# A change to a kernel

A Trainium2 kernel in Tile. Each change is traced through the code before it is run; then its result is given, and at the end why.

## The inputs

From the reference program:

~~~python
D_MODEL = 2048
BATCH = 1
SEQ = 256
DEPTH = 2
GRID_W = 64
EPS = 1e-6
ROPE_THETA = 10000.0
MIX_HALF = D_MODEL // 2
GLA_DV = 128
GLA_DK = GLA_DV // 2
GLA_HEADS = MIX_HALF // GLA_DV
GLA_LOWRANK = 16
GLA_TAU = 16.0
GLA_CHUNK = 64
NA_DH = 128
NA_HEADS = MIX_HALF // NA_DH
NA_KH = 8
NA_KW = 16
SSD_INNER = MIX_HALF
SSD_HEADDIM = 64
SSD_HEADS = SSD_INNER // SSD_HEADDIM
SSD_GROUPS = 2
SSD_STATE = 128
SSD_CONV = 5
SSD_CHUNK = 128
SSD_CONV_DIM = SSD_INNER + 2 * SSD_GROUPS * SSD_STATE
SWA_DH = 128
SWA_HEADS = MIX_HALF // SWA_DH
SWA_KV_HEADS = SWA_HEADS // 4
SWA_WINDOW = 128
SWA_BLOCK = 128
FFN_HIDDEN = -(-8 * D_MODEL // (3 * 256)) * 256
N_EVEN = (DEPTH + 1) // 2
N_ODD = DEPTH // 2
EVEN_SPLITS = (GLA_HEADS * GLA_DK, GLA_HEADS * GLA_DK, GLA_HEADS * GLA_DV, GLA_HEADS * GLA_DV,
               2 * GLA_LOWRANK, NA_HEADS * NA_DH, NA_HEADS * NA_DH, NA_HEADS * NA_DH)
EVEN_IN = sum(EVEN_SPLITS)
EVEN_MIX = GLA_HEADS * GLA_DV + NA_HEADS * NA_DH
def setup_inputs(seed: int = 0) -> dict:
    key = jax.random.key(seed)
    ks = jax.random.split(key, 24)
    f32 = jnp.float32
    def nrm(k, shape, scale):
        return jax.random.normal(k, shape, f32) * scale
    ne, no = N_EVEN, N_ODD
    dt0 = jnp.exp(jax.random.uniform(ks[17], (no, 2, SSD_HEADS), f32,
                                     minval=math.log(1e-3), maxval=math.log(1e-1)))
    return {
        'x': nrm(ks[0], (BATCH, SEQ, D_MODEL), 1.0),
        'norm_gains': 1.0 + nrm(ks[1], (DEPTH, 4, D_MODEL), 0.05),
        'ffn_w_gate': nrm(ks[2], (DEPTH, D_MODEL, FFN_HIDDEN), D_MODEL ** -0.5),
        'ffn_w_up': nrm(ks[3], (DEPTH, D_MODEL, FFN_HIDDEN), D_MODEL ** -0.5),
        'ffn_w_down': nrm(ks[4], (DEPTH, FFN_HIDDEN, D_MODEL), FFN_HIDDEN ** -0.5),
        'even_w_in': nrm(ks[5], (ne, D_MODEL, EVEN_IN), D_MODEL ** -0.5),
        'even_w_out': nrm(ks[6], (ne, EVEN_MIX, D_MODEL), EVEN_MIX ** -0.5),
        'gla_w_decay': nrm(ks[7], (ne, 2, GLA_LOWRANK, GLA_HEADS * GLA_DK), GLA_LOWRANK ** -0.5),
        'gla_b_decay': nrm(ks[8], (ne, 2, GLA_HEADS * GLA_DK), 0.1),
        'gla_norm': 1.0 + nrm(ks[9], (ne, GLA_HEADS * GLA_DV), 0.05),
        'na_rpb': nrm(ks[10], (ne, NA_HEADS, 2 * NA_KH - 1, 2 * NA_KW - 1), 0.1),
        'odd_w_in': nrm(ks[11], (no, D_MODEL, ODD_IN), D_MODEL ** -0.5),
        'odd_w_out': nrm(ks[12], (no, ODD_MIX, D_MODEL), ODD_MIX ** -0.5),
        'ssd_conv_w': nrm(ks[13], (no, SSD_CONV, SSD_CONV_DIM), SSD_CONV ** -0.5),
        'ssd_conv_b': nrm(ks[14], (no, SSD_CONV_DIM), 0.02),
        'ssd_dt_bias': dt0 + jnp.log(-jnp.expm1(-dt0)),
        'ssd_a_log': jnp.log(jax.random.uniform(ks[15], (no, 2, SSD_HEADS), f32, minval=1.0, maxval=16.0)),
        'ssd_d': 1.0 + nrm(ks[16], (no, SSD_HEADS), 0.1),
        'ssd_norm': 1.0 + nrm(ks[18], (no, SSD_INNER), 0.05),
        'swa_sink': nrm(ks[19], (no, SWA_HEADS), 0.5),
    }
def setup_inputs(seed=0):
    import zlib
    import numpy as np
    out = dict(_drawn_inputs(seed))
    spreads = {}
    factors = {'ssd_conv_b': 3.598, 'swa_sink': 29.378}
    for name, (base, spread) in spreads.items():
        noise = np.random.default_rng([zlib.crc32(name.encode()), seed]).standard_normal(out[name].shape)
        drawn = base * np.exp(spread * noise) if base else spread * noise
        out[name] = __import__('jax').numpy.asarray(drawn.astype(out[name].dtype))
    for name, factor in factors.items():
        out[name] = (out[name] * factor).astype(out[name].dtype)
    return out
~~~

## The kernel

This version passes the check below. Parts that the changes do not touch are left out, as marked.

~~~python
from collections import deque
import numpy as np
import concourse.bass as bass
import concourse.tile as tile
from concourse import mybir
F32 = mybir.dt.float32
F32R = mybir.dt.float32r
U8 = mybir.dt.uint8
AF = mybir.ActivationFunctionType
ALU = mybir.AluOpType
AX = mybir.AxisListType
PSUM = bass.MemoryType.PSUM
P = 128
D = 2048
T = 256
# ... lines 16 to 19 left out
CH = 2048
# ... lines 21 to 25 left out
RPW = 64
PREP = 200
TLSIM = True
NORM = 400
RATE0, WIDTH0 = 1.0, 5
RATE1, WIDTH1 = .9, 7
NCHUNK = 306
NQUAD = 72
LHALF = (9, 10, 331, 332)
# ... lines 35 to 46 stand in the diff
    "cc": (("swm", (2, 256)), ("ropet", (2, 2, 128))),
    "cd": (("tri", (2, 128)), ("convw", (12, 5)), ("convb", (12,)), ("dtb", (1,)),
           ("alog", (1,)), ("dskip", (8,)), ("sink", (8,)), ("snT", (8,))),
}
def constants():
    i = np.arange(P)
    lv = np.zeros((P, len(LVLS) + 1, P), np.float32)
    for j, h in enumerate(LVLS):
        blk, half = i // (2 * h), (i // h) % 2
        lv[:, j] = (blk[:, None] == blk[None, :]) & (half[:, None] != half[None, :])
# ... lines 57 to 64 left out
    half = 64
    inv = (np.float32(10000.0) ** (-np.arange(half, dtype=np.float32) / np.float32(half))).astype(np.float32)
# ... lines 67 to 70 left out
    tri = np.zeros((P, 2, P), np.float32)
    tri[:, 0] = 0.25 * (i[None, :] >= i[:, None])
    tri[:, 1] = 0.25 * (i[None, :] <= i[:, None])
    return {"ident": np.eye(P, dtype=np.float32), "lv": lv, "nawin": nawin,
            "swm": swmask, "ropet": rope, "tri": tri}
class Trunk:
    def __init__(self, tc, dr, out, stage=99):
        self.tc, self.nc, self.dr, self.out, self.stage = tc, tc.nc, dr, out, stage
        self.plan = []
# ... lines 80 to 86 stand in the diff
        self.n = 0
        self.pinned = {}
# ... lines 89 to 95 stand in the diff
        return f"{s}_{self.n}"
    def slot(self, shape, dt=F32, nm="s4"):
        return self.s4.tile(shape, dt, tag="s4", name=self.nm(nm))
    def tmp(self, shape, dt=F32, nm="t2"):
        return self.t2.tile(shape, dt, tag="t2", name=self.nm(nm))
    def mtmp(self, shape, dt=F32, nm="t2m"):
        return self.t2m.tile(shape, dt, tag="t2m", name=self.nm(nm))
    def small(self, shape, nm="sm", tag="sm"):
        return self.smp.tile(shape, F32, tag=tag, name=self.nm(nm))
    def mx(self, shape=(P, 512), nm="mx"):
        return self.pmx.tile(list(shape), F32, tag="mx", name=self.nm(nm))
    def spawn(self, gen):
        self.bg.append(gen)
    def step(self):
        for g in self.bg[:self.width]:
            if next(g, self) is self:
                self.bg.remove(g)
    def tick(self, n=1.0):
        self.credit += n * self.rate
        while self.credit >= 1.0:
            self.credit -= 1.0
            self.step()
# ... lines 118 to 136 stand in the diff
            self.prep()
        n = 2 if kind == "A" else 8
        return [tuple(v.rearrange("p (k n) -> p k n", k=n) for v in self.ready.popleft()) for _ in range(2)]
    def prep(self):
        while len(self.early) < 4 and self.nraw < 2 * NCHUNK:
            self.load_half()
        if not self.early:
            return
        self.nready += 1
        f = self.lhalf if self.nready in LHALF else self.halves if self.nready > FINE else self.quarters
        self.ready.append(f(self.early.popleft()))
    def lhalf(self, src):
        nc = self.nc
        with self.tc.high_priority(offset=PREP):
            hi = self.whi.tile([P, 1024], F32R, tag="whi", name=self.nm("whi"))
            self.pin(nc.scalar.copy(hi, src))
# ... lines 153 to 158 stand in the diff
            hi = self.whi.tile([P, 1024], F32R, tag="whi", name=self.nm("whi"))
            lo = self.wlo.tile([P, 1024], F32R, tag="wlo", name=self.nm("wlo"))
# ... lines 161 to 174 stand in the diff
        while len(self.pending) > self.lag:
            self.pending.popleft()()
    def flush(self):
        while self.pending:
            self.pending.popleft()()
    def unit_a(self, chunks, xk, evac, loose=None):
        nc = self.nc
        last = len(chunks) - 1
        ps = {}
        def part(t, ci, w, kt0, half):
            if ci == 0 and half == 0:
                ps[t] = self.pacc.tile([P, 512], F32, tag="acc", name=self.nm("acc"))
            for k in (2 * half, 2 * half + 1):
                wh, wl = w[half]
                xh, xl = xk(kt0 + k, t)
                s, e = ci == 0 and k == 0, ci == last and k == 3
                self.pin(nc.tensor.matmul(ps[t], xh, wh[:, k % 2], start=s, stop=False))
                self.pin(nc.tensor.matmul(ps[t], xh, wl[:, k % 2], start=False, stop=False))
                self.pin(nc.tensor.matmul(ps[t], xl, wh[:, k % 2], start=False, stop=e))
# ... lines 194 to 199 stand in the diff
            w = self.chunk("A", name, idx, k0, n0)
            if self.tight and (loose is None or ci < loose):
                for half in range(2):
                    part(0, ci, w, kt0, half)
                    part(1, ci, w, kt0, half)
# ... lines 205 to 212 stand in the diff
    def unit_b2(self, name, n0, xt):
        nc = self.nc
        self.flush()
        w = self.chunk("B", name, 0, 0, n0)
        ps = self.pacc.tile([P, 2, T], F32, tag="acc", name=self.nm("acc2"))
        for kt in range(16):
            wh, wl = w[kt // 8]
            wide = lambda s, e: nc.tensor.matmul(ps, wh[:, kt % 8], self.joined(kt, xt), start=s, stop=e)
            if kt < 15:
                wide(kt == 0, False)
            nc.tensor.matmul(ps[:, 0], wl[:, kt % 8], xt[0][kt // 4][:, kt % 4, :], start=False, stop=False)
# ... lines 224 to 227 left out
        t = self.tmp([P, T], nm="half")
        nc.scalar.copy(t, ps[:, 1])
        nc.vector.tensor_add(t, ps[:, 0], t)
        return t
    def unit_l(self, name, n0, xt, out, row):
        nc = self.nc
        self.flush()
        w = self.chunk("L", name, 0, 0, n0)
        ps = self.pacc.tile([P, 2, T], F32, tag="acc", name=self.nm("accl"))
# ... lines 237 to 241 left out
        nc.scalar.copy(t[:, 0], ps[0:48, 1])
        nc.scalar.copy(t[:, 1], ps[64:112, 0])
# ... lines 244 to 246 left out
    def unit_b(self, name, idx, n0, xt, kind="B"):
        nc = self.nc
        self.flush()
        w = self.chunk(kind, name, idx, 0, n0)
        ps = self.pacc.tile([P, T], F32, tag="acc", name=self.nm("accb"))
        for kt in range(16):
            wh, wl = w[kt // 8]
            xh, xl = xt[0][kt // 4][:, kt % 4, :], xt[1][kt // 4][:, kt % 4, :]
            nc.tensor.matmul(ps, wh[:, kt % 8], xh, start=kt == 0, stop=False)
            nc.tensor.matmul(ps, wh[:, kt % 8], xl, start=False, stop=False)
            nc.tensor.matmul(ps, wl[:, kt % 8], xh, start=False, stop=kt == 15)
# ... lines 258 to 260 left out
    def new_xt(self, n=4, nm="xt"):
        return ([self.slot([P, 4, T], F32R, nm + "h") for _ in range(n)],
                [self.slot([P, 4, T], F32R, nm + "l") for _ in range(n)])
    @staticmethod
    def xk(xt):
        def f(kt, t):
            sl = slice(t * P, (t + 1) * P)
            return xt[0][kt // 4][:, kt % 4, sl], xt[1][kt // 4][:, kt % 4, sl]
        return f
    def split(self, ps, hi, lo, gcol=None, tmp=None):
        nc = self.nc
        if gcol is not None:
            t = (tmp or self.tmp)([P, 4, P], nm="gx")
            nc.vector.tensor_tensor(out=t, in0=ps, in1=gcol.unsqueeze(2).broadcast_to([P, 4, P]), op=ALU.mult)
            ps = t
        nc.scalar.copy(hi, ps)
        nc.vector.tensor_sub(lo, ps, hi.bitcast(F32))
    def pin(self, ins):
        eng = ins.ins.engine
        if str(eng).split(".")[-1] in self.pinning:
            if eng in self.pinned:
                self.tc.add_manual_dep(ins.ins, self.pinned[eng], mybir.DependencyInfo(
                    mybir.DependencyClass.NoSync, mybir.DependencyReason.DATA), reason="order")
            self.pinned[eng] = ins.ins.name
        return ins
    def transpose4(self, src):
        ps = self.mx([P, 4, P], "tp")
        for j in range(4):
            self.pin(self.nc.tensor.transpose(ps[:, j, :], src[:, j * P:(j + 1) * P], self.ident))
        return ps
    def rstd(self, ssp, n, dim, out, eps=EPS):
        nc = self.nc
        if n > 1:
            s = self.small([P, 1], "ss")
            nc.vector.reduce_sum(out=s, in_=ssp, axis=AX.X)
        else:
            s = ssp
        m = self.small([P, 1], "ms")
        nc.vector.tensor_scalar(out=m, in0=s, scalar1=1.0 / dim, scalar2=eps, op0=ALU.mult, op1=ALU.add)
        nc.gpsimd.tensor_tensor(out=out, in0=m, in1=self.mhalf, op=ALU.pow)
    def sumsq(self, src, acc, scale=1.0):
        j = self.junk.tile([P, 512], mybir.dt.bfloat16, tag="junk", name=self.nm("sq"))
        return self.nc.scalar.activation(j, src, AF.Square, scale=scale, accum_out=acc)
    def begin_norm(self, li, gi):
        nc = self.nc
        xt = ([None] * 4, [None] * 4, [None] * 4)
# ... lines 307 to 312 stand in the diff
                xt[0][j], xt[1][j] = xt[2][j][:, 0], xt[2][j][:, 1]
            if j == 0:
                ssp[t] = self.small([P, 4], "nss", "nss")
                rs[t] = self.keep.tile([P, 1], F32, tag="nrs", bufs=4, name=self.nm("nrs"))
            sl = slice(t * P, (t + 1) * P)
            hi, lo = xt[0][j][:, :, sl], xt[1][j][:, :, sl]
            with self.tc.high_priority(offset=NORM):
# ... lines 320 to 344 stand in the diff
        row = self.keep.tile([P, T], F32, tag="rstdB", bufs=1, name=self.nm("rstdB"))
        ps = self.mx([P, T], "rb")
        for t in range(2):
            dg = self.tmp([P, P], nm="dg")
            nc.vector.tensor_scalar(out=dg, in0=self.ident, scalar1=rs[t], scalar2=None, op0=ALU.mult)
            nc.tensor.matmul(ps[:, t * P:(t + 1) * P], self.ones[:, 0:P], dg, start=True, stop=True)
        nc.vector.tensor_copy(row, ps)
        return row
    def post(self, li, gi, nseg, after, f=None, before=None):
        nc = self.nc
        given = f is not None
        f = f or [[None, None], [None, None]]
        gb = [None] * 4
        ssp = [self.small([P, 4], "pss", "pss") for _ in range(2)]
        rs = [self.small([P, 1], "prs", "prs") for _ in range(2)]
        prod = [[None] * 4, [None] * 4]
        state = {"si": 0}
        def reload():
            self.x = [[None, None], [None, None]]
            for t in range(2):
                for j in range(2):
                    self.load_x(t, j, nc.gpsimd)
        def seg(mk, xk):
            si = state["si"]
            state["si"] += 1
            last = si == nseg - 1
            if last:
                if before is None:
                    reload()
                for n in range(4):
                    gb[n] = self.mtmp([P, 512], nm="gb")
                    self.tc.keep_in_program_order(nc.gpsimd.dma_start(
                        out=gb[n], in_=self.dr["norm_gains"][li, gi, n * 512:(n + 1) * 512].partition_broadcast(P)))
            def add(t, ps, n, pin=False):
                if f[t][n // 2] is None:
                    f[t][n // 2] = self.slot([P, 1024], nm="f")
                d = f[t][n // 2][:, (n % 2) * 512:(n % 2) * 512 + 512]
                if si == 0 and not given:
                    nc.scalar.copy(d, ps)
                else:
                    i = nc.vector.tensor_add(d, d, ps)
                    if pin:
                        self.pin(i)
                return d
            live = {}
            def run(prog):
                for c in prog.split():
                    if c == "p":
                        self.prep()
                        continue
                    if c == "q":
                        self.pending.popleft()()
                        continue
                    t, j = int(c[0].islower()), int(c[1])
                    if c[0] not in "Xx":
                        if live[t, j] is not None:
                            next(live[t, j], None)
                        continue
                    s2 = slice((j % 2) * 512, (j % 2) * 512 + 512)
                    xs, d = self.x[t][j // 2][:, s2], prod[t][j]
                    with self.tc.high_priority(offset=NORM):
                        self.pin(nc.vector.scalar_tensor_tensor(out=xs, in0=d, scalar=rs[t], in1=xs,
                                                                op0=ALU.mult, op1=ALU.add))
                        live[t, j] = after(t, j, xs)
            for n in range(4):
                def evac(t, ps, n=n):
                    if not last:
                        return add(t, ps, n)
                    if n == 3 and t == 0:
                        self.prep()
                        self.pinning = ("PE", "DVE")
                    with self.tc.high_priority(offset=NORM):
                        d = add(t, ps, n, n == 3)
                        self.sumsq(d, ssp[t][:, n:n + 1], D ** -0.5)
                        if n == 2:
                            nc.vector.reduce_sum(out=rs[t], in_=ssp[t][:, 0:3], axis=AX.X)
                            nc.vector.tensor_scalar_add(rs[t], rs[t], EPS)
                        if n == 3:
                            nc.scalar.activation(ssp[t][:, 3:4], ssp[t][:, 3:4], AF.Identity, bias=rs[t])
                            nc.gpsimd.tensor_tensor(out=rs[t], in0=ssp[t][:, 3:4], in1=self.mhalf, op=ALU.pow)
                        p = prod[t][n] = d if n < 3 else self.tmp([P, 512], nm="pg")
                        i = (nc.gpsimd if n < 2 - t else nc.vector).tensor_mul(out=p, in0=d, in1=gb[n])
                        if n == 3:
                            self.pin(i)
                    if n == 3 and t == 0:
                        self.pinning = ("PE",)
                        self.pending.popleft()()
                        self.pending.popleft()()
                        self.pinning = ("PE", "DVE")
                if before is not None:
# ... lines 435 to 437 left out
                if last and n == 2:
                    self.pinned = {}
                    self.pinning = ("PE",)
                self.unit_a(mk(n), xk, evac, len(mk(n)) - 1 if n == 1 else None)
            if last:
                run(PROG[0])
                assert not self.pending
                def end():
                    run(PROG[2])
                    self.pinning = ()
                self.pending.extend((lambda: run(PROG[1]), lambda: None, end, lambda: None))
        return seg
    def ffn(self, li, norm, after):
        nc = self.nc
        xt, rs, _ = norm
        xk = self.xk(xt)
        def gate_up(b, take):
# ... lines 455 to 458 left out
            def ev_up(t, ps):
                h = self.tmp([P, 512], nm="h")
                nc.vector.scalar_tensor_tensor(out=h, in0=ps, scalar=rs[t], in1=sg[t], op0=ALU.mult, op1=ALU.mult)
                take(t, self.transpose4(h))
            self.unit_a([("ffn_w_gate", li, 512 * c, 512 * b, 4 * c) for c in range(4)], xk, ev_gate)
            self.unit_a([("ffn_w_up", li, 512 * c, 512 * b, 4 * c) for c in range(4)], xk, ev_up)
        f = [[self.slot([P, 1024], nm="f") for _ in range(2)] for _ in range(2)] + [self.slot([P, 1024], nm="fu")]
        self.rate, self.width = 1.0, 1
        for pi, pair in enumerate(PAIRS):
            self.squeue.extend((li, b, n) for p in COLS[pi] for b, n in (
# ... lines 469 to 522 left out
    def combos(self, h, whole):
# ... lines 524 to 529 left out
        def part(key, src):
            hi, lo = out[key]
# ... lines 532 to 538 left out
        put("t1", d)
        e = self.tmp([P, 4, P], nm="sd")
        nc.vector.tensor_sub(e, d, h[0, 0])
        put("t2", e)
# ... lines 543 to 547 left out
        put("t3", k)
# ... lines 549 to 552 left out
    def quads(self, li, pair, cols, ops, f, first):
        nc = self.nc
        for _ in range(SETTLE):
            yield
        for p in cols:
            n0, n1 = 2 * p, 2 * p + 1
            raw = {}
            def add(dst, src):
                with self.tc.high_priority(offset=PREP):
                    for a, b in zip(dst, src):
# ... lines 563 to 565 left out
            def form(key):
                if key == "t1":
                    add(r(0, n0), r(0, n1))
                if key == "t2":
                    add(r(0, n0), r(1, n1))
                    add(r(0, n1), r(1, n1))
                if key == "t4":
                    add(r(0, n0), r(1, n0))
                return {"b11": r(0, n0), "t1": r(0, n0), "t2": r(0, n0), "b22": r(1, n1) if key == "b22" else None,
                        "t3": r(0, n1), "b21": r(1, n0) if key == "b21" else None, "t4": r(0, n0)}[key]
            order = ("b11", "t1", "t2", "b22", "t3", "b21", "t4")
            ready = deque()
            def prep():
                for key in order:
                    w = form(key)
                    for i in range(2):
                        ready.append(self.halves(w[i]))
                        if i == 1 and key in ("b22", "t3", "t4"):
                            self.sload()
                        if key == "t4" and i == 0:
                            self.sload()
                        yield
            ahead = prep()
# ... lines 589 to 591 left out
            into = {"b11": ((c(0, n0), 1, True), (u, 1, True)), "t1": ((c(0, n1), 1, True), (c(1, n1), 1, True)),
                    "t2": ((u, 1, False),), "b22": ((c(0, n1), 1, False),),
                    "t3": ((c(1, n0), 1, True), (c(1, n1), -1, False)),
                    "b21": ((c(0, n0), 1, False),), "t4": ((c(1, n0), 1, False),)}
            for _ in range(AHEAD):
                next(ahead, None)
            for key in order:
                ps = self.mx([P, 512], "sq")
                x = ops[key]
                for i in range(2):
                    next(ahead, None)
                    wh, wl = (v.rearrange("p (k n) -> p k n", k=2) for v in ready.popleft())
                    for k in range(2):
                        s, e = i == 0 and k == 0, i == 1 and k == 1
                        xh, xl = x[0][:, 2 * i + k], x[1][:, 2 * i + k]
                        nc.tensor.matmul(ps, xh, wh[:, k], start=s, stop=False)
                        nc.tensor.matmul(ps, xh, wl[:, k], start=False, stop=False)
                        nc.tensor.matmul(ps, xl, wh[:, k], start=False, stop=e)
                    if i == 0:
                        yield
                for d, sign, new in into[key]:
                    if first and new:
                        nc.scalar.copy(d, ps)
# ... lines 615 to 617 left out
    def load_x(self, t, j, eng, half=None):
        if not half:
            self.x[t][j] = self.slot([P, 1024], nm="x")
        a, b = (0, 1024) if half is None else (512 * half, 512 * half + 512)
        with self.tc.high_priority():
            self.tc.keep_in_program_order(eng.dma_start(
                out=self.x[t][j][:, a:b], in_=self.xsrc[t][:, j * 1024 + a:j * 1024 + b]))
    def load_const(self, key, eng):
        parts = CONST_PARTS[key]
        n = sum(int(np.prod(p[1])) for p in parts)
        k = self.const.tile([P, n], F32, name=key) if key == "ca" else self.slot([P, n], nm=key)
        self.tc.keep_in_program_order(eng.dma_start(out=k, in_=self.dr[key]))
        c = 0
        for name, shape in parts:
# ... lines 632 to 636 left out
            elif len(shape) == 3:
                v = v.rearrange("p (a b c) -> p a b c", a=shape[0], b=shape[1])
            setattr(self, name, v)
    def setup(self, ctx):
        nc, tc, dr = self.nc, self.tc, self.dr
# ... lines 642 to 645 left out
        self.raw = pool("raw", 5)
        self.whi = pool("whi", 7)
        self.wlo = pool("wlo", 7)
        self.s4 = pool("s4", 18)
        self.s8 = pool("s8", 4)
        self.t2 = pool("t2", 4)
        self.t2m = pool("t2m", 6)
        self.junk = pool("junk", 1)
        self.pacc = pool("pacc", 4, space=PSUM)
        self.pmx = pool("pmx", 4, space=PSUM)
        self.dram = pool("dram", 1, space=bass.MemoryType.DRAM)
        self.xsrc = [self.dr["x"][t * P:(t + 1) * P] for t in range(2)]
        self.mhalf = self.const.tile([P, 1], F32, name="mhalf")
# ... lines 659 to 675 stand in the diff
        nc = self.nc
        if c is None:
            nc.vector.tensor_mul(out, ps, row)
        else:
            nc.vector.scalar_tensor_tensor(out=out, in0=ps, scalar=c, in1=row, op0=ALU.mult, op1=ALU.mult)
    def nat_unit(self, name, n0, key, silu2=False):
        rs, nc = self.in_rs, self.nc
        dst = []
        def evac(t, ps):
            if t == 0:
                dst.append(self.slot([P, 2, 512], nm=key))
            o = dst[0][:, t]
            nc.scalar.activation(o, ps, AF.Copy, scale=rs[t])
            if silu2:
                th = self.tmp([P, 512], nm="th")
                nc.scalar.activation(th, o, AF.Tanh, scale=0.5)
                nc.vector.scalar_tensor_tensor(out=o, in0=th, scalar=1.0, in1=o, op0=ALU.add, op1=ALU.mult)
            if t == 1:
                self.have[key] = dst[0]
        self.unit_a([(name, 0, 512 * c, n0, 4 * c) for c in range(4)], self.xk(self.in_xt), evac)
    def need(self, *keys):
        while any(k not in self.have for k in keys):
            yield
    def out_seg(self, seg, name, mix, ks, keys):
        self.until(lambda: all(k in self.have for k in keys))
        seg(lambda n: [(name, 0, 512 * q, 512 * n, 4 * q) for q in ks], self.xk(mix))
# ... lines 702 to 704 left out
    def even_mixers(self, norm, after):
        nc = self.nc
        self.have = {}
        self.in_xt, self.in_rs, _ = norm
# ... lines 709 to 718 left out
        nc.gpsimd.dma_start(out=lv, in_=self.dr["lv"])
# ... lines 720 to 724 left out
        for half in range(2):
            self.spawn(self.gla(half, lrT, mix))
        for half in range(2):
            t = self.slot([P, 2, 2, T], nm="gqk")
            for j in range(2):
                c0 = (2 * half + j) * P
                self.mul_row(t[:, 1, j], self.unit_b2(w, 512 + c0, xt), row)
                self.mul_row(t[:, 0, j], self.unit_b2(w, c0, xt), row, 0.125)
            self.have[f"qk{half}"] = t
# ... lines 734 to 753 left out
    def gla(self, half, lrT, mix):
        b = yield from self.gla_decay(half, lrT)
        yield from self.need(f"qk{half}")
        at, cr = yield from self.gla_attn(half, self.have[f"qk{half}"], b)
        yield from self.need(f"gv{half}", f"sg{half}")
        yield from self.gla_out(half, at, cr, self.have[f"gv{half}"], self.have[f"sg{half}"], mix)
        self.have[f"gla{half}"] = True
    def gla_decay(self, half, lrT):
# ... lines 762 to 764 left out
        for d in range(2):
            ps = self.mx([P, 2, T], "gz")
            for j in range(2):
                hp = 2 * half + j
                r = slice(32 * d, 32 * d + 16)
# ... lines 770 to 780 left out
        nc.vector.tensor_tensor_scan(b[:, 0], self.restart, m[:, 0], 0.0, ALU.mult, ALU.add)
        nc.vector.tensor_tensor_scan(b[:, 1][:, ::-1], self.restart, m[:, 1][:, ::-1], 0.0, ALU.mult, ALU.add)
        yield
        return b
    def gla_scores(self, e):
        res = [self.mx([P, 2, 2, P], "gs") for _ in range(2)]
        for tt in range(2):
            for j in range(2):
                c = j * T + tt * P
                for i in range(2):
                    r = slice(64 * i, 64 * i + 64)
# ... lines 792 to 799 left out
    def gla_attn(self, half, qk, b):
        nc = self.nc
        qkf = qk.rearrange("p a j t -> p a (j t)")
        at = self.slot([P, 2, 4, P], nm="gat")
# ... lines 804 to 829 left out
        for i, ps in enumerate(self.gla_scores(e)):
# ... lines 831 to 882 left out
    def na_head(self, u, h, nq, nk, mix):
# ... lines 884 to 886 left out
        src = bass.AP(tensor=rp.tensor, offset=rp.offset + 5 * RPW + 16 + 15 - (P - 1),
                      ap=[[1, P], [RPW, 6], [1, GRID]])
        self.tc.keep_in_program_order(nc.gpsimd.dma_start(out=b, in_=src))
# ... lines 890 to 906 left out
        ps = self.mx([P, 2, T], "as")
        sc = self.mtmp([P, 2, T], nm="sc")
        mxv = self.small([P, 2], "mxv", "mxv")
        nm = self.small([P, 2], "nmx", "mxv")
# ... lines 911 to 930 left out
        for _ in range(AY):
# ... lines 932 to 966 left out
    def odd_mixers(self, norm, after):
        nc = self.nc
        self.have, self.acs = {}, {}
        self.in_xt, self.in_rs, _ = norm
        xt, rs, w = self.in_xt, self.in_rs, "odd_w_in"
        mix = ([None] * 4, [None] * 4)
        xk = self.xk(xt)
# ... lines 974 to 992 left out
        ssp = self.small([P, 2, 2], "yss", "yss")
# ... lines 994 to 1025 left out
        ps = self.unit_b("odd_w_in", 0, 1024 + c * P, xt)
# ... lines 1027 to 1102 left out
    def ac_rows(self, k):
# ... lines 1104 to 1106 left out
        self.tc.keep_in_program_order(self.nc.gpsimd.dma_start(
            out=self.acs[k], in_=self.have["dt"][0][2 * k:2 * k + 2].partition_broadcast(P)))
    def ssd_cb(self, bc):
        nc = self.nc
        ps = self.mx([P, 2, T], "cb")
# ... lines 1112 to 1114 left out
        l0, l1 = slice(0, P), slice(P, T)
        up, lo = self.tri[:, 0], self.tri[:, 1]
        nc.vector.tensor_mul(x[:, 0], ps[:, 0, l0], up)
        nc.scalar.mul(x[:, 1], ps[:, 0, l1], 0.25)
        nc.vector.tensor_mul(x[:, 2], ps[:, 0, l0], lo)
        nc.vector.tensor_mul(x[:, 3], ps[:, 1, l1], up)
        nc.scalar.mul(x[:, 4], ps[:, 1, l0], 0.25)
        nc.vector.tensor_mul(x[:, 5], ps[:, 1, l1], lo)
        return x
    def ssd(self, g, bc, ssp):
# ... lines 1125 to 1133 left out
        parts = ((0, 256, 0, 0, 0), (256, 384, 1, 0, 0), (384, 512, 0, P, 1), (512, 768, 1, 0, 1))
        for c in range(4):
# ... lines 1136 to 1139 left out
            for i in range(2):
# ... lines 1141 to 1143 left out
                for c0, c1, d, l0, mt in parts:
                    r = 32 * d + h
                    nc.vector.tensor_scalar(out=s[:, c0:c1], in0=pb[:, d, l0:l0 + c1 - c0],
                                            scalar1=nat[:, mt, r:r + 1], scalar2=0.0, op0=ALU.subtract, op1=ALU.min)
                nc.scalar.activation(s, s, AF.Exp)
                yield
                for q, (c0, c1, d, l0, mt) in enumerate(parts):
                    r = 32 * d + h
                    if q in PSTT:
                        nc.gpsimd.tensor_scalar(out=s[:, c0:c1], in0=s[:, c0:c1], scalar1=nat[:, 2 + mt, r:r + 1],
                                                scalar2=None, op0=ALU.mult)
                        if q == PSTT[-1]:
                            e = slice(parts[PSTT[0]][0], c1)
                            nc.gpsimd.tensor_mul(out=s[:, e], in0=s[:, e], in1=cbf[:, e])
                    else:
                        nc.vector.scalar_tensor_tensor(out=s[:, c0:c1], in0=s[:, c0:c1], scalar=nat[:, 2 + mt, r:r + 1],
                                                       in1=cbf[:, c0:c1], op0=ALU.mult, op1=ALU.mult)
                sb = s.rearrange("p (b c) -> p b c", b=6)
                (nc.gpsimd if PADD else nc.vector).tensor_add(out=sb[:, 0:6:5], in0=sb[:, 0:6:5], in1=sb[:, 2:4])
                both.append(s)
# ... lines 1164 to 1166 left out
            yp = self.mx([P, T], "yp")
            for mt in range(2):
                for i in range(2):
                    r = slice(64 * i, 64 * i + 64)
# ... lines 1171 to 1173 left out
            if y is None:
                y = self.slot([P, 4, T], nm="y")
            nc.vector.scalar_tensor_tensor(out=y[:, c], in0=xT[:, c], scalar=self.dskip[:, 4 * g + c:4 * g + c + 1],
                                           in1=yp, op0=ALU.mult, op1=ALU.add)
# ... lines 1178 to 1181 left out
        for b in range(2):
            cs = slice(2 * b, 2 * b + 2)
            tp = self.mx([P, 2, T], "zT")
# ... lines 1185 to 1192 left out
        ps = self.mx([P, 2], "yss")
# ... lines 1194 to 1196 left out
        nc.vector.tensor_copy(ssp[:, :, g], ps)
        self.have[f"y{g}"] = y
        yield
    def ssd_out(self, ssp, mix):
# ... lines 1201 to 1204 left out
        rs = [self.small([P, 1], "yrs", "yrs") for _ in range(2)]
        for t in range(2):
            self.rstd(ssp[:, t], 2, 1024, rs[t], 16.0 * EPS)
        yield
        row = self.rstd_rows(rs)
        for _ in range(SY):
            yield
        for g in range(2):
            y = self.have[f"y{g}"]
            for b in range(2):
                cs = slice(2 * b, 2 * b + 2)
                for c in (2 * b, 2 * b + 1):
                    nc.vector.scalar_tensor_tensor(out=y[:, c], in0=y[:, c], scalar=self.snT[:, 4 * g + c:4 * g + c + 1],
                                                   in1=row, op0=ALU.mult, op1=ALU.mult)
                nc.scalar.copy(mix[0][g][:, cs], y[:, cs])
                nc.vector.tensor_sub(mix[1][g][:, cs], y[:, cs], mix[0][g][:, cs].bitcast(F32))
                yield
        self.have["ssd"] = True
    def run(self, ctx):
        nc = self.nc
# ... lines 1225 to 1257 stand in the diff
            keep = [self.dram.tile([P, D], F32, name=f"{name}{t}") for t in range(2)]
            def take(t, j, xs):
                nc.gpsimd.dma_start(out=keep[t][:, j * 512:(j + 1) * 512], in_=xs)
                self.xsrc[t] = keep[t]
                return piece(t, j, xs)
            return take
        for li in range(2):
            mid = self.begin_norm(li, 2)
            end = self.stage == 2 * li + 1
            (self.even_mixers, self.odd_mixers)[li](norm, last if end else saved(f"xm{li}", mid[2]))
# ... lines 1268 to 1270 left out
            norm = None if end else self.begin_norm(1, 0)
            self.ffn(li, mid, last if end else saved(f"xf{li}", norm[2]))
            if end:
                return
def tile_trunk(tc, dr, out, stage=99):
    from contextlib import ExitStack
    with ExitStack() as ctx:
        k = Trunk(tc, dr, out, stage)
        k.run(ctx)
        k.flush()
    return k.plan, k.splan
def pack_chunk(kind, w, k0, n0):
    if kind == "A":
        return w[k0:k0 + 512, n0:n0 + 512].reshape(4, P, 512).transpose(1, 0, 2).reshape(P, CH)
    if kind == "B":
        return w[:, n0:n0 + P].reshape(16, P, P).transpose(1, 0, 2).reshape(P, CH)
    z = np.zeros((16, P, P), w.dtype)
    z[:, :, 0:16] = w[:, n0:n0 + 16].reshape(16, P, 16)
    z[:, :, 32:48] = w[:, n0 + 16:n0 + 32].reshape(16, P, 16)
    return z.transpose(1, 0, 2).reshape(P, CH)
def layouts(a):
# ... lines 1292 to 1307 left out
    for nm, src in (("dtb", "ssd_dt_bias"), ("alog", "ssd_a_log")):
        col = np.zeros((P, 1), a["x"].dtype)
        col[0:16, 0], col[32:48, 0] = a[src][0, 0], a[src][0, 1]
# ... lines 1311 to 1315 left out
    for key, parts in CONST_PARTS.items():
        z[key] = np.concatenate([np.asarray(c[n]).reshape(P, -1) for n, _ in parts], 1)
    return {k: np.ascontiguousarray(v) for k, v in z.items()}
BIG = ("ffn_w_gate", "ffn_w_up", "ffn_w_down", "even_w_in", "even_w_out", "odd_w_in", "odd_w_out")
def build(small, stage=99):
    import concourse.bacc as bacc
    nc = bacc.Bacc("TRN2", target_bir_lowering=False, num_devices=1)
    dr = {k: nc.dram_tensor(k, v.shape, mybir.dt.from_np(v.dtype), kind="ExternalInput").ap() for k, v in small.items()}
    dr["sstream"] = nc.dram_tensor("sstream", (NQUAD, P, CH), F32, kind="ExternalInput").ap()
    dr["wstream"] = nc.dram_tensor("wstream", (NCHUNK, P, CH), F32, kind="ExternalInput").ap()
    out = nc.dram_tensor("y", (T, D), F32, kind="ExternalOutput").ap()
    with tile.TileContext(nc, schedule_with_timeline_sim=TLSIM) as tc:
        plan = tile_trunk(tc, dr, out, stage)
    return nc, plan
def kernel(**inputs):
# ... lines 1331 to 1333 left out
    nc, plan = build(small)
    arrays = dict(small)
    for stream, items in zip(("wstream", "sstream"), plan):
        w = np.zeros((len(items), P, CH), np.float32)
        for c, (kind, name, idx, k0, n0) in enumerate(items):
            w[c] = pack_chunk(kind, a[name][idx], k0, n0)
# ... lines 1340 to 1342 left out
~~~

## The check

Each version is built for the chip and then run in the instruction-level simulator with its race detector on. The run must end, and the outputs must be finite and agree with the reference within bounds. A version can fail by a data race, a semaphore race, a deadlock, NaN or inf, wrong values, a read of memory that it has not written, or a refusal by the build. The simulator fills memory that was never written with NaN and refuses most reads of bytes that still belong to an earlier tile. Tile gives a tile its slot at its first write; tiles of one tag take their slots in the order in which the code first writes them, while other ready work may be reordered; a deadlock over slots is found when the kernel is built.

## Change 1, to the kernel above

~~~diff
--- before.py
+++ after.py
@@ -35,12 +35,12 @@
 AHEAD, SETTLE = 2, 4
 ENDRATE = .75
 LAG = 2
-FINE = 2
 PSTT, PADD, PY, AY = (1, 2), True, True, 1
 SY = 2
 PROG = ("X0 X1 p p X2 X3 p T0 q G0 T1 q q G1 T2 p L0 L1 q p T3 G2 L2 x0 G3 x1 p x2 x3 L3",
         "", "t0 t1 g0 l0 g1 t2 l1 g2 t3 l2 g3 l3")
-START = ("w w w T0 w w G0 p L0 t0 T1", "g0 l0 p", "G1 L1 t1", "g1 l1 p T2", "p G2 L2 t2", "g2 l2 T3", "G3 L3 t3", "g3 l3")
+FINE = 2
+START = ("w w w w T0 G0 L0 p +a t0 +b G0 L0 g0 l0 p g0 l0 +a T1 +b -a -b t1 -a -b G1 L1 p G1 L1 +a +b g1 l1 p g1 l1 +a T2 +b -a -b t2 -a -b G2 L2 p s G2 L2 +a +b g2 l2 p s g2 l2 +a T3 +b -a -b t3 -a -b G3 L3 p s G3 L3 +a +b g3 l3 p s g3 l3 S +a +b -a -b -a -b")
 CONST_PARTS = {
     "ca": (("ident", (128,)), ("gT", (4, 16))),
     "cb": (("wdec", (512,)), ("bdec", (2, 4)), ("gnT", (8,)), ("nawin", (64,))),
@@ -80,7 +80,7 @@
         self.pending = deque()
         self.bg = []
         self.early = deque()
-        self.hooks, self.mid = deque(), deque()
+        self.script, self.later = None, deque()
         self.lag = 2 * LAG
         self.nraw = 0
         self.rate, self.width, self.credit = 1.0, 3, 0.0
@@ -89,7 +89,6 @@
         self.pinning = ()
         self.ready = deque()
         self.tight, self.nready = False, 0
-        self.later = []
         self.splan, self.sraw, self.squeue = [], {}, deque()
     def nm(self, s):
         self.n += 1
@@ -118,19 +117,15 @@
     def until(self, cond):
         while not cond():
             self.step()
-    def load_half(self, parts=1):
+    def load_half(self):
+        c = slice(self.nraw % 2 * 1024, self.nraw % 2 * 1024 + 1024)
         with self.tc.high_priority():
             raw = self.raw.tile([P, 1024], F32, tag="raw", name=self.nm("raw"))
-            n = 1024 // parts
-            for i in range(parts):
-                c = self.nraw % 2 * 1024 + i * n
-                self.tc.keep_in_program_order(self.nc.sync.dma_start(
-                    out=raw[:, i * n:(i + 1) * n], in_=self.dr["wstream"][self.nraw // 2][:, c:c + n]))
+            self.tc.keep_in_program_order(
+                self.nc.sync.dma_start(out=raw, in_=self.dr["wstream"][self.nraw // 2][:, c]))
         self.nraw += 1
         self.early.append(raw)
     def chunk(self, kind, name, idx, k0, n0):
-        if self.hooks and len(self.plan) == self.hooks[0][0]:
-            self.hooks.popleft()[1]()
         assert (2 * len(self.plan) + 1 in LHALF) == (kind == "L"), len(self.plan)
         self.plan.append((kind, name, idx, k0, n0))
         while len(self.ready) < 2:
@@ -153,6 +148,14 @@
             k, r = (v.rearrange("p (k n) -> p k n", k=8) for v in (hi, src))
             self.pin(nc.vector.tensor_sub(k[:, :, 64:112], r[:, :, 0:48], k[:, :, 0:48].bitcast(F32)))
         return hi, hi
+    def halves(self, src):
+        nc = self.nc
+        with self.tc.high_priority(offset=PREP):
+            hi = self.whi.tile([P, 1024], F32R, tag="whi", name=self.nm("whi"))
+            self.pin(nc.scalar.copy(hi, src))
+            lo = self.wlo.tile([P, 1024], F32R, tag="wlo", name=self.nm("wlo"))
+            self.pin(nc.vector.tensor_sub(lo, src, hi.bitcast(F32)))
+        return hi, lo
     def quarters(self, src):
         nc = self.nc
         with self.tc.high_priority(offset=PREP):
@@ -161,14 +164,6 @@
             for c in (slice(0, 512), slice(512, 1024)):
                 self.pin(nc.scalar.copy(hi[:, c], src[:, c]))
                 self.pin(nc.vector.tensor_sub(lo[:, c], src[:, c], hi[:, c].bitcast(F32)))
-        return hi, lo
-    def halves(self, src):
-        nc = self.nc
-        with self.tc.high_priority(offset=PREP):
-            hi = self.whi.tile([P, 1024], F32R, tag="whi", name=self.nm("whi"))
-            self.pin(nc.scalar.copy(hi, src))
-            lo = self.wlo.tile([P, 1024], F32R, tag="wlo", name=self.nm("wlo"))
-            self.pin(nc.vector.tensor_sub(lo, src, hi.bitcast(F32)))
         return hi, lo
     def push(self, *f):
         self.pending.extend(f)
@@ -194,6 +189,33 @@
             if ci == last and half:
                 evac(t, ps[t])
             self.tick(0.5)
+        if self.script:
+            w, at = {}, [0, 0]
+            def go(t, what):
+                ci, half = divmod(at[t], 2)
+                name, idx, k0, n0, kt0 = chunks[ci]
+                if (ci, half) not in w:
+                    if not half:
+                        self.plan.append(("A", name, idx, k0, n0))
+                    while not self.ready:
+                        self.prep()
+                    w[ci, half] = [v.rearrange("p (k n) -> p k n", k=2) for v in self.ready.popleft()]
+                wh, wl = w[ci, half]
+                if what == "a" and not at[t]:
+                    ps[t] = self.pacc.tile([P, 512], F32, tag="acc", name=self.nm("acc"))
+                for i in range(2 if what == "a" else 1):
+                    for k in range(2):
+                        x = xk(kt0 + 2 * half + k, t)
+                        self.pin(nc.tensor.matmul(ps[t], x[i], (wh if what == "a" else wl)[:, k],
+                                                  start=what == "a" and at[t] == i == k == 0,
+                                                  stop=what == "b" and at[t] == 2 * last + 1 and k == 1))
+                if what == "b":
+                    at[t] += 1
+                    if at[t] == 2 * len(chunks):
+                        evac(t, ps[t])
+            script, self.script = self.script, None
+            script(go)
+            return
         if self.tight:
             self.flush()
         for ci, (name, idx, k0, n0, kt0) in enumerate(chunks):
@@ -205,8 +227,6 @@
                 continue
             for half in range(2):
                 part(0, ci, w, kt0, half)
-                if self.mid:
-                    self.mid.popleft()()
             self.push(*(lambda h=h, ci=ci, w=w, kt0=kt0: part(1, ci, w, kt0, h) for h in range(2)))
     def joined(self, kt, xt):
         return xt[2][kt // 4][:, :, kt % 4, :]
@@ -307,6 +327,9 @@
         rs = [None, None]
         ssp = [None, None]
         gain = self.gT[:, li * 2 + gi // 2]
+        def low(hi, lo, ps, g, k):
+            self.pin(nc.vector.scalar_tensor_tensor(out=lo[:, k], in0=ps[:, k], scalar=g[k], in1=hi[:, k].bitcast(F32),
+                                                    op0=ALU.mult, op1=ALU.subtract))
         def piece(t, j, src):
             if xt[0][j] is None:
                 xt[2][j] = self.s8.tile([P, 2, 4, T], F32R, tag="s8", name=self.nm("xt"))
@@ -320,25 +343,31 @@
                 ps = self.transpose4(src)
             yield
             g = [gain[:, 4 * j + k:4 * j + k + 1] for k in range(4)]
-            with self.tc.high_priority(offset=NORM):
-                for k in range(4):
-                    if k > 1 and t == j == 0 and self.later is not None:
-                        self.pin(nc.vector.tensor_scalar(out=hi[:, k], in0=ps[:, k], scalar1=g[k], scalar2=None, op0=ALU.mult))
-                    else:
-                        self.pin(nc.scalar.mul(hi[:, k], ps[:, k], g[k]))
-            yield
-            with self.tc.high_priority(offset=NORM):
-                for k in range(4):
-                    self.pin(nc.vector.scalar_tensor_tensor(out=lo[:, k], in0=ps[:, k], scalar=g[k], in1=hi[:, k].bitcast(F32),
-                                                            op0=ALU.mult, op1=ALU.subtract))
             def sums():
-                self.sumsq(src, ssp[t][:, j:j + 1])
+                self.pin(self.sumsq(src, ssp[t][:, j:j + 1]))
                 if j == 3:
                     self.rstd(ssp[t], 4, D, rs[t])
-            if self.later is None:
+            steps = (range(4),)
+            if self.later is not None:
+                steps = range(2), range(2, 4)
+                self.later.append(sums)
+            for ks in steps:
+                with self.tc.high_priority(offset=NORM):
+                    for k in ks:
+                        self.pin(nc.scalar.mul(hi[:, k], ps[:, k], g[k]))
+                yield
+                if len(steps) == 1:
+                    continue
+                with self.tc.high_priority(offset=NORM):
+                    for k in ks:
+                        low(hi, lo, ps, g, k)
+                if ks[0] == 0:
+                    yield
+            if len(steps) == 1:
+                with self.tc.high_priority(offset=NORM):
+                    for k in range(4):
+                        low(hi, lo, ps, g, k)
                 sums()
-            else:
-                self.later.append(sums)
         return xt, rs, piece
     def rstd_rows(self, rs):
         nc = self.nc
@@ -659,17 +688,13 @@
         nc.gpsimd.memset(self.mhalf, -0.5)
         self.load_const("ca", nc.sync)
         self.x = [[None, None], [None, None]]
-        self.load_x(0, 0, nc.sync, 0)
-        self.load_half(2)
-        self.load_half(2)
-        self.load_x(1, 0, nc.sync, 0)
-        self.load_x(0, 0, nc.sync, 1)
-        self.load_half()
-        self.load_half()
-        self.load_x(1, 0, nc.sync, 1)
         for half in range(2):
             for t in range(2):
-                self.load_x(t, 1, nc.sync, half)
+                self.load_x(t, 0, nc.scalar, half)
+        for _ in range(4):
+            self.load_half()
+        self.load_x(0, 1, nc.sync)
+        self.load_x(1, 1, nc.sync)
         self.ones = self.const.tile([P, T], F32, name="ones")
         nc.vector.memset(self.ones, 1.0)
     def mul_row(self, out, ps, row, c=None):
@@ -1225,33 +1250,30 @@
         self.setup(ctx)
         norm = self.begin_norm(0, 0)
         live = {}
-        warm = self.mx([P, T], "warm")
-        def run(prog):
-            for c in prog.split():
+        def script(go):
+            warm = self.mx([P, T], "warm")
+            self.pinned, self.pinning = {}, ("Activation", "DVE", "PE")
+            for c in START.split():
                 if c == "p":
                     self.prep()
-                    continue
-                if c == "w":
+                elif c == "w":
                     self.pin(nc.tensor.matmul(warm, self.ones[:, 0:P], self.ones, start=True, stop=True))
-                    continue
-                t, j = int(c[0].islower()), int(c[1])
-                if (t, j) not in live:
-                    live[t, j] = norm[2](t, j, self.x[t][j // 2][:, (j % 2) * 512:(j % 2) * 512 + 512])
-                next(live[t, j], None)
-        self.pinned, self.pinning = {}, ("Activation", "PE")
-        run(START[0])
-        self.lag = 0
-        self.mid.extend(lambda p=p: run(p) for p in START[1:])
-        def full():
-            self.lag = 2 * LAG
+                elif c == "s":
+                    self.later.popleft()()
+                elif c == "S":
+                    self.pinning = ("PE",)
+                    while self.later:
+                        self.later.popleft()()
+                    self.later = None
+                elif c[0] in "+-":
+                    go(int(c[0] == "-"), c[1])
+                else:
+                    t, j = int(c[0].islower()), int(c[1])
+                    if (t, j) not in live:
+                        live[t, j] = norm[2](t, j, self.x[t][j // 2][:, (j % 2) * 512:(j % 2) * 512 + 512])
+                    next(live[t, j], None)
             self.pinning = ()
-        def sums():
-            for f in self.later:
-                f()
-            self.later = None
-        final = self.mid.pop()
-        self.mid.append(lambda: (final(), sums()))
-        self.hooks.append((4, full))
+        self.script = script
         def last(t, j, xs):
             nc.sync.dma_start(out=self.out[t * P:(t + 1) * P, j * 512:(j + 1) * 512], in_=xs)
         def saved(name, piece):
~~~

### Trace

1. The diff, hunk by hunk.
 - `FINE` moves below `PROG` with the same value. `START` becomes one string.
 - `__init__`: `hooks` and `mid` go, `script` comes, and `later` becomes a deque.
 - `load_half` loses `parts`. It issues one DMA per 1024-column half into tag `raw`.
 - `chunk` loses the hook call. `halves` moves, text equal.
 - `unit_a` gains `go` and the script branch (tags `acc`, `whi`, `wlo`), and loses the `mid` pops.
 - `piece` is split into two-column steps over an `mx` bank and `xt`. The sum of squares gets a pin.
 - `setup` loads x column block 0 on `nc.scalar` and block 1 whole on `nc.sync`.
 - `run` builds `script`, which is called inside the first `unit_a`.

2. Token parsing. `w`, `p`, `s` and `S` are tested before `c[0] in "+-"`, so `S` is never unpacked as a piece. `T0` gives t=0 and `t0` gives t=1. `+a` calls `go(0,"a")` and `-a` calls `go(1,"a")`. Every remaining token has two characters, so `int(c[1])` is defined.

3. Piece generator while `later` is a deque. Call 1 transposes and yields. Call 2 appends `sums`, runs the ACT mul for k=0,1 and yields. Call 3 runs `low` for k=0,1 and yields, since `ks[0] == 0`. Call 4 runs mul for k=2,3 and yields. Call 5 runs `low` for k=2,3 and ends, and `next(..., None)` absorbs the end. The string gives each (t,j) the five calls T G L G L: `T0 G0 L0 … G0 L0`, `t0 … g0 l0 … g0 l0`, and on to `t3 … g3 l3 … g3 l3`. None is left half-finished.

4. With `later` None, `steps` is `(range(4),)`. Call 2 does four muls and yields; `continue` then ends the loop; call 3 does four `low`s and `sums()`. That is the three-call form which `PROG` drives, so later norms keep their count.

5. Does each `go` follow the writes of what it reads? Half h of chunk c reads kt=4c+2h+k, that is `xt[...][c]` columns 2h and 2h+1.
 - First trip: `+a` at at[0]=0 reads columns 0,1 of j=0, written by the first G0 L0.
 - The second `+a` follows the second G0 L0 and reads columns 2,3. `-a -b` for t=1 half 0 follows both g0 l0 pairs, and its half 1 follows `t1`.
 - Middle: `G2 L2 p s G2 L2 +a +b` is at[0]=4, chunk 2 half 0, with all four columns written. t=1 reaches the same half only after both `g2 l2`.
 - Last: t=0 at 7 comes after `S`; t=1 runs 6 and 7 last.
 Counting gives eight `+b` and eight `-b`, so each evac fires once, t=0 first. An evac like `nat_unit`'s, which allocates at t==0, is satisfied.

6. Does the arithmetic keep its three terms? `a` runs `x[0]` and `x[1]` against wh; `b` runs `x[0]` against wl, because its i range is 1. The products are xh·wh, xl·wh and xh·wl. `start` is `what == "a" and at[t] == i == k == 0`, true only for the first matmul of each t; `stop` is in `b` at 7, k=1. Each `ps[t]` is a 2 KiB tile in its own bank. The Trainium skill's PSUM page says a `first_mm` clears bits over its whole bank, so the transposes and warm matmuls between, being in other tiles, clear nothing here.

7. Weights. The string has eight `p`, and t=0 pops one entry before each of its eight halves: pop 1 after p 1, pop 2 after p 2, pop 8 after p 8. t=1 finds them in `w`. `plan` gains four A entries on half==0. `ready` is empty at the end, `nready` is 8, and the next chunk prepares 9 and 10, matching `LHALF` and the assertion 2*4+1=9. `whi` and `wlo` have 7 slots; tile 8 takes the slot of tile 1, whose last reader, t=1 half 0, is much earlier in the code. `raw` has 5: setup loads 4, p 2 loads the fifth, and p 3 loads the sixth into the slot freed by p 1.

8. Can the `mx` slots close a cycle? Four slots: warm, T0, t0, T1. `t1` is the fifth and needs warm's, whose last access is the fourth `w`. T2 needs T0's, last read by the second L0; t2 needs t0's, and T3 needs T1's. T3 and t3 continue the same way. Every wait points back in the code, as do the pin chains on PE, ACT and DVE, so no cycle forms. `go` never ticks, so no background generator takes an `mx` in between.

9. A bank collision? ACT reads columns 2,3 of the transpose bank while DVE may read 0,1. The skill's PSUM page counts even two readers of one bank and quadrant as a collision. Both accesses are traced on one tile, and Tile serializes same-bank pairs of two engines within a tensor. The second G waits for the first L. This costs time only.

10. Sums. Appends run (0,0),(1,0),(0,1),(1,1),(0,2)…; the four `s` pop the first four, each already present. `S` pops the j=2 and j=3 ones, and `rstd` is traced after all four columns of `ssp[t]`, before either evac reads `rs[t]`. `junk` with one slot is rewritten by the same engine and never read. `nss` tiles are first written t=0 then t=1, which is their allocation order. The pinned `activation` hands back what `sumsq` returns.

11. x loads. half=0 allocates, since `not half` is true, and half=1 fills the rest of the same tile; block 1 has half None and allocates with all 1024 columns. Still four `s4` slots, each fully written before its transpose. Issuing from ACT is a plain HWDGE load, legal per the DMA page, and these loads have no earlier slot user to wait for.

12. Names. `norm` inside `script` is late-bound, but the script runs within `even_mixers`, before `norm` is reassigned. `xk` reads the lists lazily, so `None` entries at call time are harmless. Does anything ahead of the first `unit_a` touch `xt` or `rs` contents? Lines 709 to 718 are left out; the old code had not computed `rs` there either. The first unit must be an A unit over all of K: the old hook at plan length 4 and the seven `mid` pops agree. The removed `hooks` and `mid` have no printed reader left. `lag` stays 4 and `pending` is empty after the script.

13. Weighing. No printed line yields an unwritten read, a lost term or a cycle. The riskiest new access is the t=0 half-0 matmul on `xt` columns 0,1 while columns 2,3 are still unwritten; it is closed by `for ks in steps`, which writes exactly the columns that `kt0 + 2 * half + k` names, with G0 L0 ahead of `+a`. The left-out head of `even_mixers` keeps a small doubt. The forecast is a pass.

Verdict before the run: it passes the check (chance of passing: 86 in 100).

### Result

The version passed the check. It also gave the right result on a Trainium2 chip.

## Why change 1 passed

A near version read memory that it had not written, or went out of bounds:

~~~text
RuntimeError: Attempt to read data for sbuf tensor nrs_12_129 (id: 19) accessed memory that's uninitialized
~~~

From that version to this one:

~~~diff
--- before.py
+++ after.py
@@ -41,5 +41,5 @@
         "", "t0 t1 g0 l0 g1 t2 l1 g2 t3 l2 g3 l3")
 FINE = 2
-START = ("w w w w T0 G0 L0 p +a t0 +b G0 L0 g0 l0 p g0 l0 +a T1 +b -a -b t1 -a -b G1 L1 p G1 L1 +a +b g1 l1 p g1 l1 +a T2 +b -a -b t2 -a -b G2 L2 p s G2 L2 +a +b g2 l2 p s g2 l2 +a T3 +b -a -b t3 -a -b G3 L3 p s G3 L3 +a +b g3 l3 p s g3 l3 +a +b -a -b S -a -b")
+START = ("w w w w T0 G0 L0 p +a t0 +b G0 L0 g0 l0 p g0 l0 +a T1 +b -a -b t1 -a -b G1 L1 p G1 L1 +a +b g1 l1 p g1 l1 +a T2 +b -a -b t2 -a -b G2 L2 p s G2 L2 +a +b g2 l2 p s g2 l2 +a T3 +b -a -b t3 -a -b G3 L3 p s G3 L3 +a +b g3 l3 p s g3 l3 S +a +b -a -b -a -b")
 CONST_PARTS = {
     "ca": (("ident", (128,)), ("gT", (4, 16))),
~~~

The easiest place to break is the last evacuation of row tile 0. `go` calls `evac(t, ps[t])` at the eighth `+b`. An evac such as `nat_unit`'s reads `rs[t]`, as in `scale=rs[t]`. The `nrs` tile gets its first bytes only from `rstd`, inside the j == 3 `sums`.

The four `s` tokens run the sums for j = 0 and 1. The j = 2 and 3 sums run only at `S`. In this version `START` ends `S +a +b -a -b -a -b`, so both `rs` tiles are written before either eighth `b`.

The near version ended `+a +b -a -b S -a -b`. Its eighth `+b` came before `S`, while row tile 1 reached its eighth `-b` after it. By that count the unwritten `nrs_12_129` is very likely row tile 0's; the message names the tile but not the reader.

Tile orders a read behind writes traced before it. It cannot order the read behind a write traced later. The code decides the order, and the message confirms the unwritten read.

The trace in hindsight. The forecast was right. Step 10 decided it: `rstd` is traced "before either evac reads `rs[t]`", which is the point where the near version failed. The recount gives eight `p`, four `s`, and eight each of `+b` and `-b`, with the fifth `raw` tile loaded at the second `p`.

Step 13 ranked the matmul on half-written `xt` columns as riskiest. That access is sound, but the near version broke at the `rs` read instead.

Step 12 leaned on left-out lines for the first unit's kind and for what precedes it. The pass settles that doubt, together with the slot-cycle question of step 8. The chip gave the right result, so no harm from the bank sharing of step 9 showed there.

To carry over. When a token script interleaves deferred statistics with matmul steps, count the tokens up to the one that triggers each evacuation. Check that the token which writes the evacuation's scale comes earlier in the script, for each row tile separately.
